# A change to a kernel

A Trainium2 kernel in raw Bass. Each change is traced through the code before it is run; then its result is given, and at the end why.

## The inputs

From the reference program:

~~~python
D_MODEL = 1024
BATCH = 1
SEQ = 256
DEPTH = 2
CHUNK = 64
Q_BLOCK = 128
EPS = 1e-6
A_HEADS = 4
A_QK_DIM = 32
A_V_DIM = 64
B_HEADS = 6
B_DIM = 64
CONV_WIDTH = 4
C_HEADS = 6
C_Q_LORA = 192
C_KV_LORA = 128
C_NOPE = 64
C_ROPE = 32
C_V_DIM = 64
ROPE_THETA = 10000.0
D_MIX = A_HEADS * A_V_DIM + B_HEADS * B_DIM + C_HEADS * C_V_DIM
IN_SIZES = (A_HEADS * A_QK_DIM, A_HEADS * A_QK_DIM, A_HEADS * A_QK_DIM, A_HEADS * A_QK_DIM, A_HEADS * A_V_DIM,
            B_HEADS * B_DIM, B_HEADS * B_DIM, B_HEADS * B_DIM, B_HEADS * B_DIM, B_HEADS, B_HEADS,
            C_Q_LORA, C_KV_LORA, C_ROPE)
IN_WIDTH = sum(IN_SIZES)
D_FF = 3584
N_EXPERTS = 8
TOP_K = 2
EXPERT_BLOCK = 256
kernel_name = "hybrid_hymba_diff_mlstm_mla_moe_block"
~~~

The reference program's inputs, by name, type and shape:

~~~text
x: float32 [1, 256, 1024]
c: float32 [1, 1024]
positions: int32 [1, 256]
w_ada: float32 [2, 2, 1024, 3072]
b_ada: float32 [2, 2, 3072]
g_norm: float32 [2, 4, 1024]
w_in: float32 [2, 1024, 2668]
w_out: float32 [2, 1024, 1024]
lam_q1: float32 [2, 32]
lam_k1: float32 [2, 32]
lam_q2: float32 [2, 32]
lam_k2: float32 [2, 32]
g_diff: float32 [2, 64]
w_conv: float32 [2, 4, 768]
b_conv: float32 [2, 768]
b_igate: float32 [2, 6]
b_fgate: float32 [2, 6]
g_mlstm: float32 [2, 384]
g_q_lat: float32 [2, 192]
g_kv_lat: float32 [2, 128]
w_uq: float32 [2, 192, 576]
w_ukv: float32 [2, 128, 768]
w_gate_d: float32 [1, 1024, 3584]
w_up_d: float32 [1, 1024, 3584]
w_down_d: float32 [1, 3584, 1024]
w_router: float32 [1, 1024, 8]
b_router: float32 [1, 8]
w_gate_e: float32 [1, 8, 1024, 3584]
w_up_e: float32 [1, 8, 1024, 3584]
w_down_e: float32 [1, 8, 3584, 1024]
~~~

## The kernel

This version passes the check below. Parts that the changes do not touch are left out, as marked.

~~~python
from contextlib import ExitStack
import numpy as np
import concourse.bass as bass
from concourse import mybir
F32 = mybir.dt.float32
F32R = mybir.dt.float32r
I32 = mybir.dt.int32
U32 = mybir.dt.uint32
ALU = mybir.AluOpType
ACT = mybir.ActivationFunctionType
AX = mybir.AxisListType
P = 128
T, D, L = 256, 1024, 2
TB = T // P
KD = D // P
# ... lines 16 to 19 left out
FF, NE = 3584, 8
# ... lines 21 to 28 left out
FT = FF // P
STAGES = FT // 2
EARLY = SLOTS - D // SW
USES = 3 * STAGES
# ... lines 33 to 35 left out
HI = 3
WIDE = 192
SLOTS_E = 2 * SLOTS
C_ID, C_TRI, C_CAUS, C_MK, C_IDR, C_IOTA, C_ROT, C_FREQ, C_SEL, C_END = 0, 128, 256, 384, 512, 640, 1152, 1184, 1185, 1193
# ... lines 40 to 64 left out
def pack_params(inputs):
# ... lines 66 to 76 left out
    for l in range(L):
# ... lines 78 to 83 left out
        for i, name in enumerate(("lam_q1", "lam_q2", "lam_k1", "lam_k2")):
# ... lines 85 to 88 left out
def weight_uses():
# ... lines 90 to 104 left out
    for s in range(STAGES):
# ... lines 106 to 110 left out
        uses.append(("down", 0, s))
# ... lines 112 to 115 left out
def expert_uses():
    uses = []
    for s in range(STAGES):
        uses += [("gu", s, 0), ("gu", s, 1)]
        if s:
            uses.append(("down", s - 1))
    return uses + [("down", STAGES - 1)]
def pack_weights(inputs):
# ... lines 124 to 128 left out
    for kind, a, b in weight_uses():
# ... lines 130 to 135 left out
        elif kind == "down":
# ... lines 137 to 140 left out
def pack_experts(inputs):
    uses = expert_uses()
    out = np.empty((NE, len(uses), P, KD * SW), np.float32)
    tall = {k: inputs[f"w_{k}_e"][0].reshape(NE, KD, P, STAGES, SW) for k in ("gate", "up")}
    flat = inputs["w_down_e"][0].reshape(NE, STAGES, 2, P, D)
    for i, (kind, s, *half) in enumerate(uses):
        if kind == "down":
            out[:, i].reshape(NE, P, 2, D)[...] = flat[:, s].transpose(0, 2, 1, 3)
        else:
            for g, name in enumerate(("gate", "up")):
                k = slice(half[0] * KD // 2, (half[0] + 1) * KD // 2)
# ... lines 152 to 161 left out
ROW_SLOT = {x: i % 2 for i, x in enumerate(x for x in ADA_ORDER if x)}
# ... lines 163 to 175 left out
class Ring:
    def __init__(self, names, n):
        self.at = {name: i for i, name in enumerate(names)}
# ... lines 179 to 215 left out
def build(nc, ap, out, ypairs):
# ... lines 217 to 220 left out
    expert_at = {u: i for i, u in enumerate(expert_list)}
    assert len(expert_list) == USES and USES % SLOTS_E == 0
    use_at = {u: i for i, u in enumerate(uses)}
# ... lines 224 to 226 left out
    MS = {name: i for i, name in enumerate([(kind, l) for l in range(L) for kind in "cab"])}
    RS = {name: i for i, name in enumerate(rs_names())}
    with ExitStack() as ctx:
# ... lines 230 to 236 left out
        PG = ps("PG", [P, 2, 512])
        TRB = ps("TRB", [P, 2, 512])
        pj = [Y[:, 0, :], Y[:, 1, :]]
        sc = [Y[:, 2, :], Y[:, 3, :], PG[:, 0, :], PG[:, 1, :]]
        tr = [TRB[:, 0, :], TRB[:, 1, :]]
        Yf = Y[:, :, :].rearrange("p b c -> p (b c)")
        Yk = Yf.rearrange("p (k t) -> p k t", k=KD)
        with nc.sbuf_tensor("ring_parts", [P, SLOTS, KD * SW], F32R) as ring_parts:
# ... lines 245 to 248 left out
        with nc.sbuf_tensor("scr_parts", [P, KD * T], F32R) as scr_parts:
            pass
        scr = sb("scr", [P, KD, T])
        with nc.sbuf_tensor("h_parts", [P, 2, KD, T], F32R) as h_parts:
# ... lines 253 to 255 left out
        with nc.sbuf_tensor("con_parts", [P, C_END], F32R) as con_parts:
# ... lines 257 to 262 left out
        with nc.sbuf_tensor("arow_parts", [P, 2 * SW], F32R) as arow_parts:
# ... lines 264 to 290 left out
        with nc.sbuf_tensor("parts", [P, ARENA], F32R) as parts:
# ... lines 292 to 347 left out
        h_hi, h_lo = h_parts[:, 0, :, :], h_parts[:, 1, :, :]
# ... lines 349 to 355 left out
        assert len(w_hi_e) == HI
        x_hi, x_lo = ([h_parts[:, i, :, j * P:(j + 1) * P] for j in range(TB)] for i in range(2))
# ... lines 358 to 377 left out
        wide_lo = con[:, C_TRI:C_TRI + 4 * WIDE].rearrange("p (b t) -> p b t", b=4)
        wide_gu = shaped(rope[:, 0:4 * WIDE], 2, 2, WIDE)
        wide_act = wide_gu[:, :, 1, :]
        xe = mixT
        yeK = hT.rearrange("p k t -> p (k t)").rearrange("p (b d) -> p b d", b=TB)
        htok_hi, htok_lo = (h_parts[:, i, :, :].rearrange("p k t -> p (k t)").rearrange("p (b d) -> p b d", b=TB) for i in range(2))
# ... lines 384 to 462 left out
        gu_full = sem("gu_full")
# ... lines 464 to 466 left out
        act_ready = sem("act_ready")
# ... lines 468 to 488 left out
        conv_hi = sem("conv_hi")
        conv_lo = sem("conv_lo")
        x_split = sem("x_split")
        hi_used = sem("hi_used")
# ... lines 493 to 495 left out
        low_copied = sem("low_copied")
# ... lines 497 to 499 left out
        xg_banks = [PG[:, 0, :], PG[:, 1, :], Y[:, 0, :], Y[:, 1, :], Y[:, 2, :], Y[:, 3, :]] + tr
        xtok_banks = [[PG[:, 0, :], PG[:, 1, :]], tr]
        KINDS = ("gate", "up", "down")
        def dense_use(kind, s):
            return 3 * s + KINDS.index(kind)
        def split_free(d):
            s, kind = divmod(d - SPLITS, 3)
            return (down_done if kind == 2 else gu_full), 2 * s + 2
        def split_after(t):
            s = t // 2 + 1
            if s == STAGES:
                return []
            return [dense_use("down", s)] if t % 2 else [dense_use("gate", s), dense_use("up", s)]
# ... lines 513 to 547 left out
        def gate_up_of(m, u):
            w = SW if m > 32 else P
            if m == P:
                return PG[:, u % 2, 0:w], PG[:, u % 2, w:2 * w], slice(0, P), w
            return PG[0:P // 2, u % 2, 0:w], PG[P // 2:P, u % 2, 0:w], slice(P // 2, P), w
# ... lines 553 to 557 left out
        def units(n):
            bl = blocks(n)
            return [(s * len(bl) + j, s, j, m) for s in range(STAGES) for j, m in bl]
# ... lines 561 to 566 left out
        def at_unit(e, n, u):
            return e * FT + (FT + (u + 1) * (2 // len(blocks(n))))
        def at_own(e, n, u):
            return e * FT + (u + 1) * (2 // len(blocks(n)))
        def turns(n):
            bl = [(j, m) for j, m in blocks(n)]
            return [(i, j, m) for i, (j, m) in enumerate(sorted(bl, key=lambda x: x[1]))]
# ... lines 574 to 583 left out
        def _(sp):
# ... lines 585 to 596 left out
            for u, (kind, a, b) in enumerate(uses):
# ... lines 598 to 610 left out
            def expert_use(i, e):
                slot = ring_e[i % SLOTS_E].rearrange("p k c -> p (k c)")
                src = ap["experts"][bass.ds(e * (USES * P) + i * P, P), :]
                sp.dma_start(slot, src).then_inc(landed_e[i % SLOTS_E], 16)
            def last_use(i, e):
                kind, s = expert_list[(i - SLOTS_E) % USES][0:2]
                return down_done if kind == "down" else gu_full, e * FT + ((FT if i >= SLOTS_E else 0) + 2 * s + 2)
# ... lines 618 to 621 left out
            with sp.Fori(0, NE - 1) as e:
                for i in range(EARLY, USES):
# ... lines 624 to 628 left out
            for i in range(EARLY, USES):
# ... lines 630 to 636 left out
        def _(pe):
# ... lines 638 to 685 left out
            def ada_rows(third):
# ... lines 687 to 692 left out
                for k in range(KD):
                    for c, u in enumerate(us):
# ... lines 695 to 710 left out
            def split_product(out_, w, x, c, first, last):
                c = slice(c, c + P)
# ... lines 713 to 716 left out
            def gu_first():
                busy(PG[:, 1, :], 3)
                for d in range(2):
                    pe.wait_ge(split_lo, d + 1)
                    for k in range(KD):
                        if d == 0:
                            pe.wait_ge(h_ready, KD + k + 1)
                        c = slice(k * SW, k * SW + P)
                        mm(PG[:, d, 0:T], w_hi[d][:, c], h_hi[:, k, :], start=(k == 0), stop=False, skip_group_check=True)
                        mm(PG[:, d, 0:T], w_lo[d][:, c], h_hi[:, k, :], start=False, stop=False, skip_group_check=True)
                for k in range(KD):
                    pe.wait_ge(h_lo_ready, k + 1)
                    for d in range(2):
                        last = mm(PG[:, d, T:2 * T], w_hi[d][:, k * SW:k * SW + P], h_lo[:, k, :],
                                  start=False, stop=(k == KD - 1), skip_group_check=True)
                return last
            def gu_tile(t):
# ... lines 734 to 736 left out
                for m in range(2):
                    d = dense_use(KINDS[m], t // 2)
                    pe.wait_ge(split_lo, d + 1)
                    for k in range(KD):
                        c = slice(k * SW + t % 2 * P, k * SW + t % 2 * P + P)
                        mm(PG[:, m, :].rearrange("p (i t) -> p i t", i=2), w_hi[d % SPLITS][:, c], h_parts[:, :, k, :],
                           start=(k == 0), stop=False, skip_group_check=True)
                        last = mm(PG[:, m, 0:T], w_lo[d % SPLITS][:, c], h_hi[:, k, :],
                                  start=False, stop=(k == KD - 1), skip_group_check=True)
                return last
            def down_tile(t):
                d = dense_use("down", t // 2)
                pe.wait_ge(split_lo, d + 1)
                for k in range(KD):
                    last = split_product(Yk[:, k, :], d % SPLITS, (act_hi[:, t % 2, :], act_lo[:, t % 2, :]),
                                         t % 2 * D + k * P, t == 0 and k % 2 == 0, t == FT - 1)
                    if t == FT - 1 and k % 2 and k < KD - 1:
                        last.then_inc(y_pair, 1)
                return last
            def mixer(l):
# ... lines 757 to 782 left out
                def a_units(*units):
                    banks = [take_sc((("a", 2 * h + b), l)) for h, b in units]
                    for j in range(2):
                        for bank, (h, b) in zip(banks, units):
                            keys = (b + 1) * P
                            r = slice(AQ * h, AQ * (h + 1))
                            mm(bank[:, j * T:j * T + keys], qkA[r, j, b * P:(b + 1) * P], qkA[r, 2 + j, 0:keys],
                               start=(j == 0), stop=False, skip_group_check=True)
                    for bank, (h, b) in zip(banks, units):
# ... lines 792 to 937 left out
                for i, g in enumerate((g_a, g_b)):
# ... lines 939 to 942 left out
                def turn_mixed(name, *tiles):
                    bank = take_tr((name, l))
                    for j, f in enumerate(tiles):
# ... lines 946 to 952 left out
                for h0 in range(0, BH, 2):
# ... lines 954 to 960 left out
                    banks = [take_sc((("s", h), l)) for h in (h0, h0 + 1)]
                    for kb in range(TB):
                        for bank, h in zip(banks, (h0, h0 + 1)):
                            r = slice(BD * (h % 2), BD * (h % 2) + BD)
# ... lines 965 to 1046 left out
            for t in range(FT + 1):
                if t < FT:
                    gu_tile(t).then_inc(gu_full, 1)
                if t == 3:
                    ada_columns(ADA_DENSE)
                if t >= 1:
                    pe.wait_ge(act_ready, t)
# ... lines 1054 to 1095 left out
            for i in range(2):
                columns = slice(i * PAIRS // 2, (i + 1) * PAIRS // 2)
# ... lines 1098 to 1102 left out
            every = slice(0, PAIRS)
# ... lines 1104 to 1115 left out
            pe.sem_inc(ye_ready, 2)
            def landed_unit(e, *unit):
                i = expert_at[unit]
                pe.wait_ge(landed_e[i % SLOTS_E], e * (16 * USES // SLOTS_E) + 16 * (i // SLOTS_E + 1))
                return ring_e[i % SLOTS_E].rearrange("p k c -> p (k c)")
            def turn(e, n, u, m):
                pe.wait_ge(act_ready, at_unit(e, n, u))
# ... lines 1123 to 1132 left out
            def expert_whole(e, n):
                def gate_up(s):
                    w = [landed_unit(e, "gu", s, h).rearrange("p (k c) -> p k c", k=KD // 2) for h in range(2)]
                    if s >= 2:
                        pe.wait_ge(act_ready, at_unit(e, n, s - 2))
                    bank = PG[:, s % 2, :]
                    width = gate_up_of(n, s)[3]
                    for k in range(KD):
                        for i in range(P // n):
                            last = mm(bank[i * n:(i + 1) * n, 0:width], xe[:, k, 0:n],
                                      w[k // 4][:, k % 4, i * width:(i + 1) * width], start=(k == 0), stop=(k == KD - 1))
                    last.then_inc(gu_full, 2)
                def down(s):
                    w = landed_unit(e, "down", s).rearrange("p (f c) -> p f c", f=2)
                    pe.wait_ge(at_ready, at_own(e, n, s))
                    if s == 0:
                        pe.wait_ge(ye_ready, e * 2 + 2)
                    for f in range(2):
                        for o, c, width in outputs(0, n):
                            last = mm(o, actT[:, s % 2, f, 0:n], w[:, f, c:c + width],
                                      start=(s == 0 and f == 0), stop=(s == STAGES - 1 and f == 1))
                    last.then_inc(down_done, 2)
                for i in range(STAGES + 2):
                    if i < STAGES:
                        gate_up(i)
                    if 1 <= i <= STAGES:
                        turn(e, n, i - 1, n)
                    if i >= 2:
                        down(i - 2)
                pe.sem_inc(hi_used, USES)
            def hi_ready(e, q):
                pe.wait_ge(conv_hi, e * USES + q + 1)
            def lo_ready(e, q):
# ... lines 1166 to 1171 stand in the diff
                    lo = w_lo_e[q % SLOTS_E].rearrange("p (k g f c) -> p k f g c", k=KD // 2, g=2, f=2)
                    hi_ready(e, q)
                    for i, bank in enumerate(banks):
                        both = bank[:, 0:2 * n].rearrange("p (v t) -> p v t", v=2)
                        for k in range(KD // 2):
                            last = mm(both, hi[:, k, i // 2, i % 2, :], h_parts[:, :, h * KD // 2 + k, 0:n],
                                      start=(h == 0 and k == 0), stop=False, skip_group_check=True)
                    last.then_inc(hi_used, 1)
                    lo_ready(e, q)
                    for i, bank in enumerate(banks):
                        for k in range(KD // 2):
                            last = mm(bank[:, 0:n], lo[:, k, i // 2, i % 2, :], h_parts[:, 0, h * KD // 2 + k, 0:n],
                                      start=False, stop=(h == 1 and k == KD // 2 - 1), skip_group_check=True)
                    if h == 1:
                        last.then_inc(gu_full, 2)
                def down_rest(s):
                    w = landed_unit(e, "down", s).rearrange("p (f c) -> p f c", f=2)
                    pe.wait_ge(act_ready, e * FT + FT + 2 * s + 2)
                    if s == 0:
                        pe.wait_ge(ye_ready, e * 2 + 2)
                    for f in range(2):
                        for o, c, width in outputs(1, n - P):
                            last = mm(o, wide_act[:, f, P:n], w[:, f, c:c + width],
                                      start=(s == 0 and f == 0), stop=(s == STAGES - 1 and f == 1))
                    last.then_inc(down_done, 1)
                def down_part(s, a, w, opens=False, closes=False):
                    w = w.rearrange("p (f c) -> p f c", f=2)
                    for f in range(2):
                        for o, c, width in outputs(0, P):
                            last = mm(o, a[:, s % 2, f, :], w[:, f, c:c + width],
                                      start=(opens and s == 0 and f == 0), stop=(closes and s == STAGES - 1 and f == 1))
                    return last
                def down(s):
                    q = expert_at["down", s]
                    hi_ready(e, q)
                    pe.wait_ge(at_ready, e * FT + 2 * s + 2)
                    down_part(s, at_hi, w_hi_e[q % HI], opens=True)
# ... lines 1209 to 1226 stand in the diff
                step = 2 // len(bl)
                def gate_up_part(s, h, x, w, opens=False, closes=False):
                    w = w.rearrange("p (k c) -> p k c", k=KD // 2)
                    for i, j, m in bl:
                        bank = PG[:, (s * len(bl) + i) % 2, :]
                        for k in range(KD // 2):
                            last = mm(bank, x[j][:, h * KD // 2 + k, :], w[:, k, :],
                                      start=(opens and k == 0), stop=(closes and k == KD // 2 - 1))
                        if closes:
                            last.then_inc(gu_full, step)
                    return last
                def gate_up(s):
                    for i, j, m in bl:
                        u = s * len(bl) + i
                        if u >= 2:
                            pe.wait_ge(act_ready, at_unit(e, n, u - 2))
                    for h in range(2):
                        q = expert_at["gu", s, h]
                        hi_ready(e, q)
                        if s == 0 and h == 0:
                            pe.wait_ge(x_split, e * 4 + 2)
                        gate_up_part(s, h, x_hi, w_hi_e[q % HI], opens=(h == 0))
                        if s == 0 and h == 0:
                            pe.wait_ge(x_split, e * 4 + 4)
                        gate_up_part(s, h, x_lo, w_hi_e[q % HI]).then_inc(hi_used, 1)
                        lo_ready(e, q)
                        gate_up_part(s, h, x_hi, w_lo_e[q % SLOTS_E], closes=(h == 1))
                def down_part(s, a, w, opens=False, closes=False):
                    w = w.rearrange("p (f c) -> p f c", f=2)
                    for i, j, m in bl:
                        u = s * len(bl) + i
                        for f in range(2):
                            for o, c, width in outputs(j, m):
                                last = mm(o, a[:, u % 2, f, :], w[:, f, c:c + width],
                                          start=(opens and s == 0 and f == 0), stop=(closes and s == STAGES - 1 and f == 1))
# ... lines 1262 to 1264 left out
                def down(s):
                    q = expert_at["down", s]
                    if s == 0:
                        pe.wait_ge(ye_ready, e * 2 + 2)
                    hi_ready(e, q)
                    pe.wait_ge(at_ready, at_own(e, n, s * len(bl) + len(bl) - 1))
                    down_part(s, at_hi, w_hi_e[q % HI], opens=True)
                    down_part(s, at_lo, w_hi_e[q % HI]).then_inc(hi_used, 1)
                    lo_ready(e, q)
                    down_part(s, at_hi, w_lo_e[q % SLOTS_E], closes=True)
                for s in range(STAGES + 1):
                    if s < STAGES:
                        gate_up(s)
                    if s:
                        down(s - 1)
                    if s < STAGES:
# ... lines 1281 to 1297 left out
        def _(act_e):
            ae = act_e
            def run(out_, in_, func, **kw):
                return nc.scalar.activation(out_, in_, func, **kw)
# ... lines 1302 to 1316 left out
            def squares_post(n, *js):
                for j in js:
                    if n == 1:
                        ae.wait_ge(*((y_pair, j + 1) if j < 3 else (down_done, FT)))
# ... lines 1321 to 1325 left out
            def ada_rows(third):
# ... lines 1327 to 1330 left out
                run(arow[:, ROW_SLOT[third], :], tr[TR.bank(name)][:, 0:SW], ACT.Copy).then_inc(tr_free[TR.bank(name)], 1)
            def mixer(l):
# ... lines 1333 to 1353 left out
                for b in range(TB):
                    bank, free = pj_item(f"lat{b}")
                    run(lat[:, b, :], bank[:, 0:LATW], ACT.Copy)
# ... lines 1357 to 1361 left out
                run(qkA[:, 0:2, :], bank.rearrange("p (a t) -> p a t", a=2), ACT.Copy, scale=SC_A).then_inc(free, 1)
                def raw_pair(i):
                    bank, free = pj_item(f"qk{i}")
                    run(raw[:, 2 * i:2 * i + 2, CW - 1:], bank.rearrange("p (a t) -> p a t", a=2), ACT.Copy).then_inc(free, 1)
                def at(h):
                    bank, free = tr_item(f"at{h}")
                    run(aT[:, h, :], bank[:, 0:3 * P], ACT.Copy).then_inc(free, 1)
# ... lines 1369 to 1376 left out
                for p in range(3):
                    bank, free = pj_item(f"uq{p}")
                    run(qall[0:96, 2 * p:2 * p + 2, :], bank[0:96, :].rearrange("p (a t) -> p a t", a=2), ACT.Copy,
# ... lines 1380 to 1392 left out
                run(obt[:, 0:2, :], bank.rearrange("p (a t) -> p a t", a=2), ACT.Copy).then_inc(free, 1)
                bank, free = pj_item("ob1")
                run(obt[:, 2, :], bank[:, 0:T], ACT.Copy).then_inc(free, 1)
# ... lines 1396 to 1405 left out
                def pt(u):
# ... lines 1407 to 1409 left out
                    run(PT[:, p, o:o + n], bank[:, 0:n], ACT.Copy).then_inc(free, 1)
# ... lines 1411 to 1417 left out
                run(aK[:, :], bank[:, 0:12], ACT.Copy)
                run(em[:, :], bank[:, 12:24], ACT.Exp).then_inc(free, 1)
                bank, free = tr_item("mt0")
                run(mixT[:, 0:2, :], bank.rearrange("p (a t) -> p a t", a=2), ACT.Copy, scale=gd[:, l:l + 1]).then_inc(free, 1)
# ... lines 1422 to 1432 left out
                run(mixT[:, 5:7, :], bank.rearrange("p (a t) -> p a t", a=2), ACT.Copy).then_inc(free, 1)
                bank, free = tr_item("mt2")
                run(mixT[:, 7, :], bank[:, 0:T], ACT.Copy).then_inc(free, 1)
# ... lines 1436 to 1445 left out
            for j in range(4):
                run(xT[:, 2 * j:2 * j + 2, :], Yk[:, 2 * j:2 * j + 2, :], ACT.Copy).then_inc(y_quarter, 1)
# ... lines 1448 to 1458 left out
            def split(d):
# ... lines 1460 to 1463 left out
                run(w_hi[d % SPLITS], ring[:, slot_of[u], :, :].rearrange("p k c -> p (k c)"),
                    ACT.Copy).then_inc(split_hi, 1)
# ... lines 1466 to 1477 left out
            for t in range(FT):
                ae.wait_ge(gu_full, t + 1)
                ae.wait_ge(gu_summed, t)
                run(low_part, PG[:, :, T:2 * T], ACT.Copy).then_inc(low_out, 1)
# ... lines 1482 to 1498 left out
            run(gt2[:, :, 1], gt2[:, :, 0], ACT.Exp).then_inc(gap_exp, 1)
            ae.wait_ge(y_full, 4)
            for q in range(4):
                run(htok_hi[:, q // 2, (q % 2) * 512:(q % 2 + 1) * 512], Y[:, q, :], ACT.Copy).then_inc(htok_ready, 1)
            for k in range(0, KD, 2):
                ae.wait_ge(xg_full, k + 1)
                run(xs[:, k * PAIRS:(k + 1) * PAIRS], xg_banks[k], ACT.Copy).then_inc(xs_ready, 1)
            for b in range(TB):
                ae.sem_inc(y_stored[b], 16)
            ae.wait_ge(table_ready, 1)
            ae.wait_ge(xs_ready, KD)
            def silu(e, n, u, m):
                gate, up, r, width = gate_up_of(m, u)
                ae.wait_ge(gu_full, at_unit(e, n, u))
                if u >= 2:
                    ae.wait_ge(act_ready, at_unit(e, n, u - 2))
                run(sgK[r, u % 2, 0:width], gate, ACT.Silu).then_inc(silu_done, 2 // len(blocks(n)))
            def weights_hi(e, q):
                ae.wait_ge(landed_e[q % SLOTS_E], e * (16 * USES // SLOTS_E) + 16 * (q // SLOTS_E + 1))
                if q >= HI:
                    ae.wait_ge(hi_used, e * USES + (q - HI + 1))
                    ae.wait_ge(conv_lo, e * USES + (q - HI + 1))
                run(w_hi_e[q % HI], ring_e[q % SLOTS_E].rearrange("p k c -> p (k c)"), ACT.Copy).then_inc(conv_hi, 1)
            def turned_hi(e, n, u, m):
                ae.wait_ge(tp_full, at_own(e, n, u))
                if u >= 2:
                    ae.wait_ge(down_done, at_unit(e, n, u - 2))
                run(at_hi[:, u % 2, :, 0:m], turned_of(m, u), ACT.Copy).then_inc(athi_ready, 2 // len(blocks(n)))
            def expert_whole(e, n):
                for u, s, j, m in units(n):
                    silu(e, n, u, m)
                ae.sem_inc(conv_hi, USES)
                ae.sem_inc(athi_ready, FT)
                ae.sem_inc(low_copied, STAGES)
# ... lines 1533 to 1547 stand in the diff
                    elif s < STAGES - 1:
                        weights_hi(e, expert_at["gu", s + 1, 0])
                    evict(s)
                    if 0 < s < STAGES - 1:
                        weights_hi(e, expert_at["gu", s + 1, 1])
                    weights_hi(e, expert_at["down", s])
            def expert_split(e, n):
                bl = turns(n)
                done = HI + 1
                for q in range(done):
                    weights_hi(e, q)
                for s in range(STAGES):
                    for i, j, m in bl:
                        silu(e, n, s * len(bl) + i, m)
                    while done < min(3 * s + 5, USES):
                        weights_hi(e, done)
                        done += 1
                    for i, j, m in bl:
                        turned_hi(e, n, s * len(bl) + i, m)
                    if done < USES:
                        weights_hi(e, done)
                        done += 1
                ae.sem_inc(low_copied, STAGES)
            def expert(e, n):
                (expert_whole if n < P else expert_split if n % P == 0 else expert_wide)(e, n)
                ae.wait_ge(down_done, e * FT + 2 * FT)
                for b in range(TB):
                    ae.wait_ge(y_stored[b], e * 16 + 16)
                for j, m in blocks(n):
                    for piece, c, width in outputs(j, m):
                        if c < D // 2:
                            last = run(yeK[0:m, j, c:c + width], piece, ACT.Copy)
                last.then_inc(ye_ready, 1)
                ae.wait_ge(ye_ready, e * 2 + 4)
# ... lines 1582 to 1584 left out
                if len(blocks(n)) == 1:
                    ae.sem_inc(y_stored[1], 16)
            experts(ae, "act", expert)
            for b in range(TB):
                ae.wait_ge(y_back[b], 32)
                run(y1[:, b, :], y1[:, b, :], ACT.Copy, scale=gt2[:, b, 0:1]).then_inc(y1_scaled, 1)
# ... lines 1591 to 1595 left out
        def _(ve):
# ... lines 1597 to 1611 left out
            def mean(kind, n):
# ... lines 1613 to 1615 left out
                V.tensor_scalar(meps[:, :], bank[:, 0:TB], 1.0 / (32 * D), EPS, ALU.mult, ALU.add).then_inc(free, 1)
# ... lines 1617 to 1633 left out
            def post(n):
# ... lines 1635 to 1638 left out
                for k in range(KD // 2, KD):
                    ve.wait_ge(upd_ready, KD * n + k + 1)
                    V.tensor_tensor(xT[:, k, :], xT[:, k, :], scr[:, k, :], ALU.add).then_inc(x_updv, 1)
            def ada(third):
# ... lines 1643 to 1647 left out
                m = slice(g * KD, (g + 1) * KD)
                V.tensor_tensor(mod[:, n, m].rearrange("p (c j) -> p j c", j=2), cols,
                                bada[:, n, m].rearrange("p (c j) -> p j c", j=2), ALU.add).then_inc(free, 1)
# ... lines 1651 to 1653 left out
                if g == 1:
                    mark(V.scalar_tensor_tensor(gs[:, n, :], mod[:, n, m], 1.0, gn[:, l, s, :], ALU.add, ALU.mult))
                if g == 2:
                    mark(V.tensor_tensor(gg[:, n, :], mod[:, n, m], gn[:, l, s + 1, :], ALU.mult))
            def mixer(l):
# ... lines 1659 to 1668 left out
                def combine(h):
# ... lines 1670 to 1683 left out
                    for b in range(TB):
                        u, n = 2 * h + b, (b + 1) * P
                        last = V.scalar_tensor_tensor(aA[:, h % 2, b * P:b * P + n], E[:, u % 4, 0:n], rc[:, u, 0:1],
                                                      E[:, u % 4, T:T + n], ALU.mult, ALU.add)
# ... lines 1688 to 1694 left out
                V.tensor_scalar(ms[:, MS[("c", l)], 0:4], ss[:, :], EPS, None, ALU.add).then_inc(mean_ready, 1)
# ... lines 1696 to 1712 left out
                V.tensor_scalar(g_i[0:BH, :], bank[0:BH, T:2 * T], bg[:, l, 0:1], None, ALU.add).then_inc(free, 1)
                bank, free = tr_item("lf", l)
                V.tensor_scalar(g_f[0:BH, :], bank[0:BH, 0:T], bg[:, l, 1:2], None, ALU.add).then_inc(free, 1)
# ... lines 1716 to 1720 left out
                G = slice(0, BH)
                zero = scr[G, 7, :]
                mark(V.scalar_tensor_tensor(g_f[G, :], g_f[G, :], 0.0, g_e[G, :], ALU.min, ALU.subtract))
                settle()
                mark(V.tensor_tensor_scan(g_b[G, :], g_f[G, :], zero, 0.0, ALU.add, ALU.add))
                settle()
                mark(V.tensor_tensor(g_a[G, :], g_i[G, :], g_b[G, :], ALU.subtract))
# ... lines 1728 to 1730 left out
                mark(V.scalar_tensor_tensor(g_b[G, :], g_b[G, :], -1.0, g_m[G, 0:T], ALU.mult, ALU.subtract))
# ... lines 1732 to 1735 left out
                def conv(i):
                    ve.wait_ge(*pj_done(f"qk{i}", l))
                    settle()
                    for c in (2 * i, 2 * i + 1):
                        mark(V.tensor_scalar(cv[:, c, :], raw[:, c, CW - 1:CW - 1 + T], wc[:, l, CW - 1, c:c + 1],
                                             bc[:, l, c:c + 1], ALU.mult, ALU.add))
                    for j in range(CW - 2, -1, -1):
                        settle()
                        for c in (2 * i, 2 * i + 1):
                            last = V.scalar_tensor_tensor(cv[:, c, :], raw[:, c, j:j + T], wc[:, l, j, c:c + 1],
                                                          cv[:, c, :], ALU.mult, ALU.add)
# ... lines 1747 to 1767 left out
                R = slice(CN, CN + CR)
                for i in range(4):
# ... lines 1770 to 1777 left out
                    V.tensor_tensor(dst, bank, qcos[R, 2 * i:2 * i + nh, :], ALU.add).then_inc(sc_free[SC.bank(name)], 1)
# ... lines 1779 to 1785 left out
                mark(V.tensor_reduce(red[:, 0:8], sqj[:, 0:8 * AV].rearrange("p (a d) -> p a d", d=AV), AX.X, ALU.add))
                settle()
                V.tensor_scalar(ms[:, MS[("a", l)], 0:8], red[:, 0:8], 1.0 / AV, EPS, ALU.mult, ALU.add).then_inc(mean_ready, 1)
# ... lines 1789 to 1835 left out
                for b, (bank, free) in enumerate(bo):
# ... lines 1837 to 1839 left out
                mark(V.tensor_reduce(red[:, :], sqj[:, :].rearrange("p (a d) -> p a d", d=BD), AX.X, ALU.add))
                settle()
                V.tensor_scalar(ms[:, MS[("b", l)], 0:12], red[:, :], 1.0 / BD, EPS, ALU.mult, ALU.add).then_inc(mean_ready, 1)
# ... lines 1843 to 1864 left out
            R = slice(CN, CN + CR)
# ... lines 1866 to 1875 left out
            for part in (PI_1, PI_2, PI_3):
                mark(V.scalar_tensor_tensor(ang, k_f, -part, ang, ALU.mult, ALU.add))
                settle()
            def wrap(x):
                mark(V.tensor_scalar(w_, x, PI_LOW, -TWO_PI, ALU.is_gt, ALU.mult))
                settle()
                mark(V.tensor_tensor(x, x, w_, ALU.add))
                settle()
            wrap(ang)
            mark(V.tensor_scalar(c_, ang, np.pi / 2, None, ALU.add))
# ... lines 1886 to 1896 left out
            for l in range(L):
                mark(V.tensor_tensor(lam_v[:, l, 1:2], lam_e[:, 1, l:l + 1], lam_e[:, 0, l:l + 1], ALU.subtract))
            settle()
            for l in range(L):
                mark(V.tensor_scalar(lam_v[:, l, 1:2], lam_v[:, l, 1:2], -LAM0[l], None, ALU.add))
            settle()
            mixer(0)
            def split(d):
                ve.wait_ge(split_hi, d + 1)
                V.tensor_tensor(w_lo[d % SPLITS],
                                ring[:, slot_of[slot_of_dense(d)], :, :].rearrange("p k c -> p (k c)"),
                                w_hi[d % SPLITS].bitcast(F32), ALU.subtract).then_inc(split_lo, 1)
# ... lines 1909 to 1912 left out
            for k in range(KD):
                ve.wait_ge(h_ready, KD + k + 1)
                V.scalar_tensor_tensor(h_lo[:, k, :], hT[:, k, :], mod[:, 1, k:k + 1], h_hi[:, k, :].bitcast(F32),
                                       ALU.add, ALU.subtract).then_inc(h_lo_ready, 1)
            split(2)
            for t in range(FT):
                ve.wait_ge(low_out, t + 1)
                V.tensor_tensor(gu_sum[:, t % 2, :, :], PG[:, :, 0:T], low_part, ALU.add).then_inc(gu_summed, 1)
# ... lines 1921 to 1928 left out
                V.tensor_tensor(act_lo[:, t % 2, :], act, act_hi[:, t % 2, :].bitcast(F32),
                                ALU.subtract).then_inc(act_ready, 1)
# ... lines 1931 to 1943 left out
            V.tensor_tensor(lg, bank[:, 0:TB * NE].rearrange("p (b e) -> p b e", b=TB),
                            rbias.rearrange("p (o e) -> p o e", o=1).to_broadcast([P, TB, NE]), ALU.add).then_inc(free, 1)
# ... lines 1946 to 1951 left out
            V.tensor_tensor(gt2[:, :, 0:1], mx8[:, :, 1:2], mx8[:, :, 0:1], ALU.subtract).then_inc(gap_ready, 1)
# ... lines 1953 to 1959 left out
            V.tensor_tensor(Mm, oh[:, :, 0, :], oh[:, :, 1, :], ALU.add).then_inc(routed, 1)
            def low_rows(b):
                for q in (2 * b, 2 * b + 1):
                    o = slice((q % 2) * 512, (q % 2 + 1) * 512)
                    ve.wait_ge(htok_ready, q + 1)
                    V.tensor_tensor(htok_lo[:, b, o], Y[:, q, :], htok_hi[:, b, o].bitcast(F32),
                                    ALU.subtract).then_inc(hlo_ready, 1)
# ... lines 1967 to 1970 left out
            mark(V.tensor_tensor_scan(upto, total, zero8, 0.0, ALU.add, ALU.add))
            settle()
            mark(V.tensor_tensor(upto, upto, total, ALU.subtract))
            settle()
            mark(V.tensor_tensor(pos, bank[:, 0:TB * NE].rearrange("p (b e) -> p b e", b=TB),
                                 upto.rearrange("p (o e) -> p o e", o=1).to_broadcast([P, TB, NE]), ALU.add))
# ... lines 1977 to 1983 left out
            mark(V.tensor_reduce(slot, ohp.rearrange("p b c e -> p (b c) e"), AX.X, ALU.add))
            settle()
            for o in (slice(0, PAIRS // 2), slice(PAIRS // 2, PAIRS)):
# ... lines 1987 to 1989 left out
                for b in range(TB):
                    V.scalar_tensor_tensor(sel[:, b, o], iota[:, o], slot[:, 2 * b + 1:2 * b + 2], sel[:, b, o].bitcast(F32),
                                           ALU.is_equal, ALU.add).then_inc(sel_ready, 1)
# ... lines 1993 to 1996 left out
            ve.sem_inc(table_ready, 1)
            ve.wait_ge(gap_exp, 1)
            mark(V.tensor_scalar(gt2[:, :, 2:3], gt2[:, :, 1:2], 1.0, None, ALU.add))
            settle()
            mark(V.reciprocal(gt2[:, :, 0:1], gt2[:, :, 2:3]))
            settle()
            mark(V.tensor_tensor(gt2[:, :, 3:4], gt2[:, :, 1:2], gt2[:, :, 0:1], ALU.mult))
            settle()
            for k in range(1, KD, 2):
                ve.wait_ge(xg_full, k + 1)
                V.tensor_copy(xs[:, k * PAIRS:(k + 1) * PAIRS], xg_banks[k]).then_inc(xs_ready, 1)
            def gated(e, n, u, m):
                gate, up, r, width = gate_up_of(m, u)
                ve.wait_ge(silu_done, at_unit(e, n, u))
                V.tensor_tensor(actK[r, u % 2, 0:width], up, sgK[r, u % 2, 0:width],
                                ALU.mult).then_inc(act_ready, 2 // len(blocks(n)))
            def weights_lo(e, q):
                ve.wait_ge(conv_hi, e * USES + q + 1)
                V.tensor_tensor(w_lo_e[q % SLOTS_E], ring_e[q % SLOTS_E].rearrange("p k c -> p (k c)"),
                                w_hi_e[q % HI].bitcast(F32), ALU.subtract).then_inc(conv_lo, 1)
            def turned_lo(e, n, u, m):
                ve.wait_ge(athi_ready, at_own(e, n, u))
                if u >= 2:
                    ve.wait_ge(down_done, at_unit(e, n, u - 2))
                V.tensor_tensor(at_lo[:, u % 2, :, 0:m], turned_of(m, u), at_hi[:, u % 2, :, 0:m].bitcast(F32),
                                ALU.subtract).then_inc(at_ready, 2 // len(blocks(n)))
            def turned_whole(e, n, u, m):
                ve.wait_ge(tp_full, at_own(e, n, u))
                if u >= 2:
                    ve.wait_ge(down_done, at_unit(e, n, u - 2))
                V.tensor_copy(actT[:, u % 2, :, 0:m], turned_of(m, u)).then_inc(at_ready, 2 // len(blocks(n)))
            def expert_whole(e, n):
                for u, s, j, m in units(n):
                    gated(e, n, u, m)
                    turned_whole(e, n, u, m)
                ve.sem_inc(conv_lo, USES)
                ve.sem_inc(x_split, 4)
# ... lines 2034 to 2049 stand in the diff
                    ve.wait_ge(athi_ready, e * FT + 2 * s + 2)
                    V.tensor_tensor(at_lo[:, s % 2, :, :], wide_act[:, :, 0:P], at_hi[:, s % 2, :, :].bitcast(F32),
                                    ALU.subtract).then_inc(at_ready, 2)
# ... lines 2053 to 2062 stand in the diff
                        if s < STAGES - 1:
                            weights_lo(e, expert_at["gu", s + 1, 0])
                    gated_wide(s)
                    if 0 < s < STAGES - 1:
                        weights_lo(e, expert_at["gu", s + 1, 1])
                down_lo(STAGES - 1)
            def expert_split(e, n):
                bl = turns(n)
                ve.wait_ge(xe_ready, e + 1)
                for i, j, m in bl:
                    V.tensor_copy(x_hi[j], xe[:, :, j * P:(j + 1) * P]).then_inc(x_split, 2 // len(bl))
                ve.wait_ge(x_split, e * 4 + 2)
                for i, j, m in bl:
                    V.tensor_tensor(x_lo[j], xe[:, :, j * P:(j + 1) * P], x_hi[j].bitcast(F32),
                                    ALU.subtract).then_inc(x_split, 2 // len(bl))
                done = HI + 1
                for q in range(done):
                    weights_lo(e, q)
                for s in range(STAGES):
                    for i, j, m in bl:
                        gated(e, n, s * len(bl) + i, m)
                    while done < min(3 * s + 5, USES):
                        weights_lo(e, done)
                        done += 1
                    for i, j, m in bl:
                        turned_lo(e, n, s * len(bl) + i, m)
                    if done < USES:
                        weights_lo(e, done)
                        done += 1
            def expert(e, n):
                (expert_whole if n < P else expert_split if n % P == 0 else expert_wide)(e, n)
                ve.wait_ge(down_done, e * FT + 2 * FT)
                for b in range(TB):
                    ve.wait_ge(y_stored[b], e * 16 + 16)
# ... lines 2097 to 2102 left out
            def halves(banks):
                return [(banks[i], slice(i * 512, (i + 1) * 512)) for i in range(2)]
            for b in range(TB):
                ve.wait_ge(y1_scaled, b + 1)
                ve.wait_ge(y_back[b], 32)
                V.scalar_tensor_tensor(y2[:, b, :], y2[:, b, :], gt2[:, b, 3:4], y1[:, b, :], ALU.mult,
                                       ALU.add).then_inc(y_summed, 1)
            ve.wait_ge(end_full, 2)
            for b in range(TB):
                ve.wait_ge(ysq_ready, b + 1)
                V.tensor_scalar(msq[:, b:b + 1], msq[:, b:b + 1], 1.0 / D, EPS, ALU.mult, ALU.add).then_inc(msq_ready, 1)
            for b in range(TB):
# ... lines 2115 to 2118 left out
                for x, o in halves(xtok_banks[b]):
                    last = V.tensor_tensor(y1[:, b, o], y1[:, b, o], x, ALU.add)
# ... lines 2121 to 2125 left out
        def _(po):
# ... lines 2127 to 2132 left out
            def update(n):
                for k in range(KD // 2):
                    po.wait_ge(upd_ready, KD * n + k + 1)
                    G.tensor_tensor(xT[:, k, :], xT[:, k, :], scr[:, k, :], ALU.add).then_inc(x_upd, 1)
            def mixer(l):
# ... lines 2138 to 2143 left out
                R = slice(CN, CN + CR)
# ... lines 2145 to 2156 left out
                G.tensor_scalar(obt, obt, 1.0, 0.5, ALU.add, ALU.mult).then_inc(obt_ready, 1)
# ... lines 2158 to 2179 left out
            with po.Fori(0, NE) as e:
                start = po.value_load(first[0:1, bass.ds(e, 1)], min_val=0, max_val=PAIRS)
                po.wait_ge(gu_full, e * FT + FT)
                src = xs[:, bass.ds(start, KD * PAIRS)].rearrange("p (k s) -> p k s", k=KD)
                G.tensor_copy(xe[:, :, :], src[:, :, 0:T]).then_inc(xe_ready, 1)
            po.wait_ge(down_done, FT * NE + FT)
# ... lines 2186 to 2189 left out
            for b in range(TB):
                for c, to in enumerate((y1, y2)):
# ... lines 2192 to 2213 left out
~~~

## The check

Each version is built for the chip and then run in the instruction-level simulator with its race detector on. The run must end, and the outputs must be finite and agree with the reference within bounds. A version can fail by a data race, a semaphore race, a deadlock, NaN or inf, wrong values, a read of memory that it has not written, or a refusal by the build. The simulator fills memory that was never written with NaN and refuses most reads of bytes that still belong to an earlier tile. The race detector takes semaphore waits and drains, with what follows from them, as order. Queue order serves between TensorE's matmuls and transposes, except in the row-tile case below; on another engine it does not order a compute instruction's write after an earlier compute instruction's read, whatever the distance. It also counts as data races, when nothing orders them, two engines on one PSUM bank and 32-partition quadrant, reads included; two matmuls from different row tiles of one tiling mode into one bank and quadrant; and two Pool instructions in which different Q7 cores both read or both write the same 16 partitions, the cores being counted from each operand's start partition. A wait on an engine's compute instruction covers its earlier compute instructions. Most reads of SBUF or PSUM bytes last written under another tensor's name are refused, padding included.

## Change 1, to the kernel above

~~~diff
--- before.py
+++ after.py
@@ -1166,6 +1166,17 @@
                 pe.wait_ge(conv_lo, e * USES + q + 1)
             def expert_wide(e, n):
                 banks = [PG[:, 0, :], PG[:, 1, :], tr[0], tr[1]]
+                def gate_up_whole():
+                    for h in range(2):
+                        w = landed_unit(e, "gu", 0, h).rearrange("p (k g f c) -> p k f g c", k=KD // 2, g=2, f=2)
+                        for i, bank in enumerate(banks):
+                            for k in range(KD // 2):
+                                last = mm(bank[:, 0:n], w[:, k, i // 2, i % 2, :], xe[:, h * KD // 2 + k, 0:n],
+                                          start=(h == 0 and k == 0), stop=(h == 1 and k == KD // 2 - 1))
+                        if h == 0:
+                            last.then_inc(hi_used, 1)
+                    last.then_inc(gu_full, 2)
+                    pe.sem_inc(hi_used, 1)
                 def gate_up_half(s, h):
                     q = expert_at["gu", s, h]
                     hi = w_hi_e[q % HI].rearrange("p (k g f c) -> p k f g c", k=KD // 2, g=2, f=2)
@@ -1209,18 +1220,17 @@
                     down_part(s, at_lo, w_hi_e[q % HI]).then_inc(hi_used, 1)
                     lo_ready(e, q)
                     down_part(s, at_hi, w_lo_e[q % SLOTS_E], closes=True).then_inc(down_done, 1)
-                pe.wait_ge(x_split, e * 4 + 4)
-                for s in range(STAGES + 1):
+                gate_up_whole()
+                for s in range(1, STAGES + 1):
                     if s < STAGES:
-                        if s:
-                            pe.wait_ge(act_ready, e * FT + FT + 2 * s - 1)
+                        pe.wait_ge(act_ready, e * FT + FT + 2 * s - 1)
+                        pe.wait_ge(x_split, e * 4 + 3)
                         gate_up_half(s, 0)
-                    if s:
-                        down_rest(s - 1)
+                    down_rest(s - 1)
                     if s < STAGES:
+                        pe.wait_ge(x_split, e * 4 + 4)
                         gate_up_half(s, 1)
-                    if s:
-                        down(s - 1)
+                    down(s - 1)
                 pe.sem_inc(tp_full, FT)
             def expert_split(e, n):
                 bl = turns(n)
@@ -1533,15 +1543,18 @@
             def expert_wide(e, n):
                 def evict(s):
                     ae.wait_ge(gu_full, e * FT + FT + 2 * s + 2)
-                    for i, pair in enumerate((PG, TRB)):
-                        last = run(wide_lo[:, 2 * i:2 * i + 2, 0:n], pair[:, :, n:2 * n], ACT.Copy)
-                    last.then_inc(low_copied, 1)
+                    if s:
+                        for i, pair in enumerate((PG, TRB)):
+                            last = run(wide_lo[:, 2 * i:2 * i + 2, 0:n], pair[:, :, n:2 * n], ACT.Copy)
+                        last.then_inc(low_copied, 1)
+                    else:
+                        ae.sem_inc(low_copied, 1)
                     ae.wait_ge(act_ready, e * FT + FT + 2 * s + 1)
                     run(wide_gu[:, :, 0, 0:n], wide_gu[:, :, 0, 0:n], ACT.Silu).then_inc(silu_done, 2)
                     ae.wait_ge(act_ready, e * FT + FT + 2 * s + 2)
                     run(at_hi[:, s % 2, :, :], wide_act[:, :, 0:P], ACT.Copy).then_inc(athi_ready, 2)
-                for q in range(HI):
-                    weights_hi(e, q)
+                ae.sem_inc(conv_hi, 2)
+                weights_hi(e, expert_at["gu", 1, 0])
                 for s in range(STAGES):
                     if s == 0:
                         weights_hi(e, expert_at["gu", 1, 1])
@@ -2034,16 +2047,25 @@
             def expert_wide(e, n):
                 ve.wait_ge(xe_ready, e + 1)
                 V.tensor_copy(h_parts[:, 0, :, 0:n], xe[:, :, 0:n]).then_inc(x_split, 2)
-                ve.wait_ge(x_split, e * 4 + 2)
-                V.tensor_tensor(h_parts[:, 1, :, 0:n], xe[:, :, 0:n], h_parts[:, 0, :, 0:n].bitcast(F32),
-                                ALU.subtract).then_inc(x_split, 2)
+                def low_rows_of(h):
+                    ve.wait_ge(x_split, e * 4 + 2)
+                    k = slice(h * KD // 2, (h + 1) * KD // 2)
+                    V.tensor_tensor(h_parts[:, 1, k, 0:n], xe[:, k, 0:n], h_parts[:, 0, k, 0:n].bitcast(F32),
+                                    ALU.subtract).then_inc(x_split, 1)
                 def gated_wide(s):
-                    ve.wait_ge(low_copied, e * STAGES + (s + 1))
                     if s:
+                        ve.wait_ge(low_copied, e * STAGES + (s + 1))
                         ve.wait_ge(at_ready, e * FT + 2 * s)
+                    else:
+                        ve.wait_ge(gu_full, e * FT + FT + 2)
                     for f, pair in enumerate((PG, TRB)):
-                        last = V.tensor_tensor(wide_gu[:, f, :, 0:n], pair[:, :, 0:n], wide_lo[:, 2 * f:2 * f + 2, 0:n], ALU.add)
+                        if s:
+                            last = V.tensor_tensor(wide_gu[:, f, :, 0:n], pair[:, :, 0:n], wide_lo[:, 2 * f:2 * f + 2, 0:n], ALU.add)
+                        else:
+                            last = V.tensor_copy(wide_gu[:, f, :, 0:n], pair[:, :, 0:n])
                     last.then_inc(act_ready, 1)
+                    if s == 0:
+                        low_rows_of(1)
                     ve.wait_ge(silu_done, e * FT + FT + 2 * s + 2)
                     V.tensor_tensor(wide_act[:, :, 0:n], wide_act[:, :, 0:n], wide_gu[:, :, 0, 0:n],
                                     ALU.mult).then_inc(act_ready, 1)
@@ -2053,10 +2075,12 @@
                 def down_lo(s):
                     ve.wait_ge(down_done, e * FT + FT + 2 * s + 1)
                     weights_lo(e, expert_at["down", s])
-                for q in range(HI):
-                    weights_lo(e, q)
+                ve.sem_inc(conv_lo, 2)
+                weights_lo(e, expert_at["gu", 1, 0])
                 for s in range(STAGES):
                     if s == 0:
+                        ve.wait_ge(hi_used, e * USES + 1)
+                        low_rows_of(0)
                         weights_lo(e, expert_at["gu", 1, 1])
                     else:
                         down_lo(s - 1)
~~~

### Trace

1. Hunks in order.
 - PE `gate_up_whole`: multiplies raw landed slots q0 and q1 by `xe` into PG0, PG1, tr0, tr1, columns 0:n. It raises `hi_used` by 1 (h=0) and `gu_full` by 2, then does `pe.sem_inc(hi_used, 1)`.
 - PE loop: starts at s=1, and one `x_split` wait at +4 becomes waits at +3 and +4.
 - ACT `evict(0)`: no copy to `wide_lo`, only `ae.sem_inc(low_copied, 1)`.
 - ACT start: `conv_hi` +2 by sequencer, then only q2 is converted.
 - VE: `low_rows_of(h)` halves the write of `h_parts[:, 1]`. `gated_wide(0)` waits on `gu_full` and copies.
 - VE start: `conv_lo` +2, then q2. `low_rows_of(0)` follows a wait on `hi_used`.

2. Indices. `expert_uses` gives gu(0,0)=0, gu(0,1)=1, gu(1,0)=2, gu(1,1)=3, down0=4, gu(2,0)=5, gu(2,1)=6, down1=7, and at the end gu(13,0)=38, gu(13,1)=39, down12=40, down13=41. STAGES is 14, USES 42, FT 28. The first HI = 3 conversions were q0, q1 and q2, so a raise of 2 plus q2 gives the same totals.

3. Operands of the new matmul. A slot holds 2048 values per partition, and `"p (k g f c) -> p k f g c"` with k=4, g=2, f=2 leaves c=128. The stationary operand is 128x128 with unit step, and the moving operand is `xe[:, 0..7, 0:n]`. Contraction is over 128 partitions, so there is no row tiling. Does the dtype fit? `expert_whole` multiplies the same `xe` and the same `landed_unit` slots, with the operands exchanged, so both are already read as one legal pair. Output is n columns of fp32 in one bank, with n between 129 and 255 (the `wide_lo` width is 192). The Trainium skill (PSUM) limits one output to 512 fp32 in one bank, and this holds.

4. Values. Bank i uses `i // 2` as f and `i % 2` as g, as `gate_up_half` does. The VE copy writes `wide_gu[:, f, :, 0:n]` from PG for f=0 and TRB for f=1, whose two banks are gate and up. Then ACT applies Silu to `[:, :, 0, 0:n]` and VE multiplies into `wide_act`. Start is at h=0, k=0 for each bank and stop at h=1, k=3: eight products, the full D=1024. The full-precision product needs no low part, so columns n:2n are not needed at s=0, and nobody reads them there.

5. Is `xe` ready when PE reads it? The removed `pe.wait_ge(x_split, e * 4 + 4)` followed VE's `xe_ready` wait and covered it. `gate_up_whole` prints only waits on `landed_e`. But the printed `expert_whole` of PE also reads `xe[:, k, 0:n]` at its first stage after `landed_unit` alone, and it passes. Its `xe_ready` wait can therefore only be in the left-out lines 1281 to 1297, where the PE `expert` dispatch sits. Whether that wait also precedes the wide branch is not printed. This stays open, with the common placement the plain reading.

6. PSUM reuse at expert entry. Were the previous readers of PG and tr seen by PE? A whole expert's last `down` waits `at_ready`, raised by the VE copy out of tr, and its `turn` waits `act_ready`, raised after the PG reads. A wide expert's last `down(13)` waits `at_ready` to e*FT+28, which follows VE's sum, itself after `low_copied` from ACT. A split expert's `at_ready` follows `athi_ready`. All reads are covered. For e=0, these banks were read into `xs`, and Pool reads `xs` before raising `xe_ready`; its own wait is in left-out lines, and the same point as step 5 applies.

7. First stage on banks. PE raises `gu_full` to e*FT+FT+2 on the last matmul. VE waits exactly that, copies PG and TRB, and raises `act_ready` +1. ACT reads no PSUM in `evict(0)`, so ACT and VE share no bank there. PE waits `e * FT + FT + 2 * s - 1` = +1 at s=1 before `gate_up_half(1, 0)` writes. Both VE reads precede that raise. Closed.

8. `h_parts`. VE copies part 0 (`x_split` +2), then waits +2 in each `low_rows_of`. Half 0 brings +3 and half 1 brings +4, in that VE order. PE's half 0 reads k 0..3 of both parts after +3, while VE may write k 4..7 of part 1: disjoint. Half 1 reads after +4. Prior readers are finished, since VE ended the last expert on `down_done` e*FT+2*FT. Pool's overwrite of `xe` waits for the expert's whole `gu_full`, whose later stages follow +4, so the late VE reads are covered.

9. Deadlock? ACT: +2, q2 (no wait below HI), then q3 waits `hi_used` +1 and `conv_lo` +1. VE: +2, q2 after `conv_hi` +3, then waits `hi_used` +1, which PE raises in `gate_up_whole`, whose own waits are on landed data alone. VE's q3 follows ACT's q3. Then `gu_full`, copy, half 1, `silu_done`, product. ACT: Silu after `act_ready` +1, `at_hi` after +2, then q4 with `hi_used` +2 and `conv_lo` +2. PE at s=1: q2 ready, `down_rest(0)` needs `act_ready` +2, half 1 needs q3, `down(0)` needs q4. No cycle.

10. Middle and last trips. ACT at s=1 converts q5 and needs `hi_used` +3, raised by PE's q2. Raises continue one per use to 42. At s=14 PE does `down_rest(13)` and `down(13)` only. `low_copied` gets 1+13 = 14, `conv_hi` and `conv_lo` 2+40 = 42, `x_split` 4. Totals match.

11. Ring slots. SP reloads a gu slot after `gu_full` 2s+2, raised by the last matmul of h=1, which covers h=0 before it. No VE or ACT access of q0 or q1 remains.

12. `hi_used` mixes a matmul's raise with a sequencer raise. Can `pe.sem_inc(hi_used, 1)` fire before the h=0 matmul finishes? The Trainium skill (PSUM) warns that a sequencer instruction waits for dispatch, not completion, and TensorE's queue is 64 deep. Sixteen matmuls of h=1 stand between. If it did fire early, the wait at +1 could be met by either raise. What would break? ACT's q3 writes `w_hi_e[0]`, VE writes `h_parts[:, 1]`, and q4 writes `w_hi_e[1]`; the whole matmuls read none of these. So no data is at risk. A report of a semaphore race depends on whether the detector counts the raise as ordered behind its own queue's matmul; the check says a wait on an engine's instruction covers earlier ones, which favours order.

13. The other sequencer raises. `conv_hi`, `conv_lo` and `low_copied` are raised by sequencer first and by engine afterwards, and the earlier expert's raises were awaited, so no threshold has two candidates. In `evict(0)` nobody waits on `low_copied` +1, and VE's first wait is +2.

14. Weighing. Numbers, banks, halves and counts close. The riskiest new access is PE's read of `xe`, resting on a left-out wait that `expert_whole` also needs. Second is the `hi_used` pair of raises, harmless to data but possibly a semaphore race. The riskiest access closed by printed lines is the reuse of PG and TRB at s=1, closed by the wait on `act_ready` at `2 * s - 1`. The forecast is a pass, with a semaphore race as the main alternative.

Verdict before the run: it passes the check (chance of passing: 66 in 100).

### Result

The version failed with a semaphore race.

~~~text
SemaphoreRace: PE (I-6617) increments semaphore 208:hi_used from 169 to 170 and is not ordered after Activation (I-12405)'s wait for it >= 169, which can be met by PE (I-6599) (incremented it to 169) and also by this update: on hardware the wait may pass after either.
~~~

## Trying a fix

Step 12 named this fault but leaned towards order. The wait for 169 (4 * 42 + 1) can be met by the `h == 0` matmul's raise or by `pe.sem_inc(hi_used, 1)`, which awaits no completion. Both counts belong on that matmul, since neither guards a `w_hi_e` read.

~~~diff
--- before.py
+++ after.py
@@ -1175,7 +1175,6 @@
                                           start=(h == 0 and k == 0), stop=(h == 1 and k == KD // 2 - 1))
                         if h == 0:
-                            last.then_inc(hi_used, 1)
+                            last.then_inc(hi_used, 2)
                     last.then_inc(gu_full, 2)
-                    pe.sem_inc(hi_used, 1)
                 def gate_up_half(s, h):
                     q = expert_at["gu", s, h]
~~~

One matmul now takes `hi_used` up by 2, so the waits for +1 and +2 have one source, and the next raise is a later matmul of the same engine. The total stays 42. Releasing +2 earlier exposes no data, because the whole product reads neither `w_hi_e` nor `h_parts`. The remaining risk is a hidden second fault, chiefly the read of `xe`, which likely rests on a left-out wait. Chance of passing: 85 in 100.

The patched version passed the check.

The pass confirms that the raise of 2 on the `h == 0` matmul removes the reported race and that no second fault lay behind it in the simulator; the patched version was not run on a chip. It cures the order and gives up only the separate second count, so `hi_used` says nothing about h=1, which no reader needs. A wait for `e * USES + 1` before `pe.sem_inc` would also order the raises.

## Why change 1 failed

The Trainium skill (PSUM) gives the rule: a sequencer instruction waits only for earlier ones to be dispatched, so its raise is no sign that a matmul has completed. In the earlier kernel every printed `hi_used` raise of `expert_wide` sat on a matmul, and matmuls complete in program order.

By the code no data would suffer on a chip (not run): the released waits let ACT and VE overwrite only what `gate_up_whole` does not read.

The trace in hindsight. Step 12 found the pair and even cited the dispatch rule, then leaned on "a wait on an engine's instruction covers earlier ones, which favours order". That rule needs a wait, and none on the h=0 matmul stands between the raises: only the h=1 landed wait and sixteen matmuls, which do not order a sequencer raise after the h=0 matmul. The check forbids the race whether or not data is at risk, so step 12's own facts gave the failure, and step 14 ranked it below a pass.

Step 3 gives n "between 129 and 255", although `wide_lo` is only 192 wide, so the views fit at most 192. The conclusion about one bank is unaffected.

Step 5 says that the `xe_ready` wait can "only" be in lines 1281 to 1297, which the print does not show: other lines are left out too, the definition of `experts` among them. The open `xe` question of steps 5 and 6 concerns code that the repair leaves alone, and the patched version passed the check.

To carry over. When a change adds a bare `sem_inc` on an engine after a `then_inc` of the same semaphore on one of its instructions, look for a wait that can be met by the first raise and also by the bare raise in its place; unless the bare raise is ordered after that wait or after the raises that the wait counted, it is a semaphore race even if no data depends on it.
